# A change to a kernel

A Trainium2 kernel in raw Bass. Each change is traced through the code before it is run; then its result is given, and at the end why.

## The inputs

From the reference program:

~~~python
D_MODEL = 1024
BATCH = 1
SEQ = 512
DEPTH = 2
DEC_BATCH = 1
DEC_SEQ = 32
PAST_LEN = 1024
CHUNK = 64
N_MIXERS = 2
N_SB_LAYERS = (DEPTH + N_MIXERS - 1) // N_MIXERS
N_RW_LAYERS = DEPTH // N_MIXERS
SB_HEADS = 16
SB_HEAD_DIM = D_MODEL // SB_HEADS
Q_BLOCK = 128
RW_HEAD_DIM = 64
RW_HEADS = D_MODEL // RW_HEAD_DIM
RW_DECAY_LORA = max(32, int(round(1.8 * D_MODEL ** 0.5 / 32)) * 32)
RW_AAA_LORA = max(32, int(round(1.8 * D_MODEL ** 0.5 / 32)) * 32)
RW_MV_LORA = max(32, int(round(1.3 * D_MODEL ** 0.5 / 32)) * 32)
RW_GATE_LORA = max(32, int(round(0.6 * D_MODEL ** 0.8 / 32)) * 32)
RW_GN_EPS = 64e-5
N_MEM = 256
XA_HEADS = 4
XA_HEAD_DIM = D_MODEL // XA_HEADS
FFN_HIDDEN = ((8 * D_MODEL // 3 + 255) // 256) * 256
NORM_EPS = 1e-6
kernel_name = 'hybrid_stickbreak_rwkv7_stream'
~~~

The reference program's inputs, by name, type and shape:

~~~text
x_prompt: float32 [1, 512, 1024]
x_sample: float32 [1, 32, 1024]
mem_prompt: float32 [1, 256, 1024]
cache_sb_k: float32 [1, 1, 1024, 16, 64]
cache_sb_v: float32 [1, 1, 1024, 16, 64]
state_rwkv_wkv: float32 [1, 1, 16, 64, 64]
state_rwkv_shift: float32 [1, 1, 1024]
cache_mem_k: float32 [2, 1, 256, 4, 256]
cache_mem_v: float32 [2, 1, 256, 4, 256]
norm_mix: float32 [2, 1024]
norm_xattn: float32 [2, 1024]
norm_ffn: float32 [2, 1024]
norm_mem: float32 [2, 1024]
norm_final: float32 [1024]
sb_w_qkv: float32 [1, 1024, 3072]
sb_w_o: float32 [1, 1024, 1024]
rw_mu: float32 [1, 6, 1024]
rw_w_r: float32 [1, 1024, 1024]
rw_w_k: float32 [1, 1024, 1024]
rw_w_v: float32 [1, 1024, 1024]
rw_w_o: float32 [1, 1024, 1024]
rw_w0: float32 [1, 1024]
rw_w1: float32 [1, 1024, 64]
rw_w2: float32 [1, 64, 1024]
rw_a0: float32 [1, 1024]
rw_a1: float32 [1, 1024, 64]
rw_a2: float32 [1, 64, 1024]
rw_v0: float32 [0, 1024]
rw_v1: float32 [0, 1024, 32]
rw_v2: float32 [0, 32, 1024]
rw_g1: float32 [1, 1024, 160]
rw_g2: float32 [1, 160, 1024]
rw_k_k: float32 [1, 1024]
rw_k_a: float32 [1, 1024]
rw_r_k: float32 [1, 16, 64]
rw_lnx_w: float32 [1, 1024]
rw_lnx_b: float32 [1, 1024]
xa_w_q: float32 [2, 1024, 1024]
xa_w_kv: float32 [2, 1024, 2048]
xa_w_o: float32 [2, 1024, 1024]
ffn_w_gate_up: float32 [2, 1024, 5632]
ffn_w_down: float32 [2, 2816, 1024]
~~~

## The kernel

This version passes the check below. Parts that the changes do not touch are left out, as marked.

~~~python
from contextlib import ExitStack, contextmanager
import numpy as np
import concourse.bass as bass
from concourse import mybir
F32 = mybir.dt.float32
F32R = mybir.dt.float32r
I32 = mybir.dt.int32
BF16 = mybir.dt.bfloat16
ALU = mybir.AluOpType
ACT = mybir.ActivationFunctionType
AX_X = mybir.AxisListType.X
P = 128
D = 1024
KT = D // P
SEQ = 512
DEC = 32
T = SEQ + DEC
HALF = T // 2
PAST = 1024
NMEM = 256
HD = 64
PAIRS = D // P
XH = 4
FF = 2816
FT = FF // P
# ... lines 26 to 28 left out
L = 64
REGION = KT * T
RING = 4
UNIT_KT = 8
LORA = 64
# ... lines 34 to 40 stand in the diff
ROWS_B = [("rw_mu", 48), ("state_rwkv_shift", 8)]
class Job:
    def __init__(self, n, kt, src, moving=None, parts=None, kp=P, m=lambda u: P, slot=lambda u: u,
                 opens=lambda u: True, closes=lambda u: True, tokens=T, per=RING):
        self.n, self.src, self.moving, self.parts, self.kp, self.m = n, src, moving, parts, kp, m
        self.kt = kt if callable(kt) else lambda u: kt
        self.slot, self.opens, self.closes, self.tokens, self.per = slot, opens, closes, tokens, per
        self.bank = lambda q: 2 * q
        self.iters = n // per
        self.ready = None
        self.rounds = per // RING
# ... lines 52 to 54 left out
        self.base, self.splits, self.emptied = c.rounds, c.splits, list(c.emptied)
# ... lines 56 to 62 left out
def done(c, job, u, it=0):
    return c.unit_done[u % RING], it * job.rounds + (job.base + u // RING + 1)
def out_of(c, job, u, it=0):
    q = job.slot(u)
    return c.slot_emptied[q], it * len(job.closing(q)) + (job.emptied[q] + job.before(q, u) + 1)
# ... lines 68 to 72 left out
class Parts:
    def __init__(self, c, high, low, k=KT, t=T, high_at=0):
        self.high = c.region(high, k, t, high_at, F32R)
        self.full, self.low = c.region(low, k, t), c.region(low, k, t, dtype=F32R)
class Core:
    def __init__(self, nc, ctx, ins, outs):
        self.nc, self.ctx, self.ins, self.outs = nc, ctx, ins, outs
        self.base = self.base_of(nc)
        ctx.enter_context(nc.sbuf_tensor("arena", [P, 10 * REGION], F32))
# ... lines 82 to 87 stand in the diff
        self.weights_landed = [nc.alloc_semaphore(f"weights_landed{s}") for s in range(RING)]
        self.weights_high = [nc.alloc_semaphore(f"weights_high{s}") for s in range(RING)]
        self.weights_split = [nc.alloc_semaphore(f"weights_split{s}") for s in range(RING)]
        self.splits = 0
        self.unit_done = [nc.alloc_semaphore(f"unit_done{s}") for s in range(RING)]
        self.slot_emptied = [nc.alloc_semaphore(f"slot_emptied{s}") for s in range(RING)]
        self.rounds = 0
        for sem in self.slot_emptied:
# ... lines 96 to 105 left out
    def sem(self, name, primed=False):
        self.stage_sems.append(self.nc.alloc_semaphore(f"{name}_{self.stages}"))
        if primed:
            self.nc.sync.sem_inc(self.stage_sems[-1], PRIMED)
        return self.stage_sems[-1]
# ... lines 111 to 122 left out
    def tile(self, name, shape, dtype=F32):
        return self.ctx.enter_context(self.nc.sbuf_tensor(name, shape, dtype))
    def ring_words(self):
        return self.ring[:].rearrange("p s k n -> p (s k n)")
    def region(self, r, k=KT, t=T, at=0, dtype=F32):
        return self.flat(r, k * t, at, dtype).rearrange("p (k t) -> p k t", k=k)
    def flat(self, r, n, at=0, dtype=F32):
        a = r * REGION + at
        if (a, n, dtype) not in self.views:
            name = f"words_{a}_{n}" + ("_r" if dtype == F32R else "")
            self.views[a, n, dtype] = self.nc.alloc_sbuf_tensor_at(name, [P, n], dtype, offset=self.base + 4 * a, align_bytes=4)
        return self.views[a, n, dtype][:]
def take_high(c, high, full):
    return c.nc.vector.tensor_scalar(high, full, 1.0, None, ALU.mult)
def take_low(c, low, full, high):
    return c.nc.vector.tensor_tensor(low, full, high.bitcast(F32), ALU.subtract)
def load_unit(c, sp, job, it, u):
    s = u % RING
    sp.dma_start(c.ring[0:job.kp, s, 0:job.kt(u), 0:job.m(u)], job.src(it, u)).then_inc(c.weights_landed[s], 16)
def stream_weights(c, sp, job, nxt):
    base = job.base
# ... lines 144 to 155 left out
def multiply_unit(c, pe, job, it, u, x_ready=None, beside=None):
# ... lines 157 to 162 left out
    if job.ready and u in job.ready:
# ... lines 164 to 167 left out
        high, low = c.high_r[:, s % 2], c.ring_r[:, s]
        x_high, x_low = job.parts(u)
# ... lines 170 to 185 left out
def multiply_units(c, pe, job, norm=None):
# ... lines 187 to 193 left out
    full, low, high = c.ring[:, s, 0:n, :], c.ring_r[:, s, 0:n, :], c.high_r[:, s % 2, 0:n, :]
    dve.wait_ge(c.weights_landed[s], it * (16 * job.rounds) + 16 * (job.base + u // RING + 1))
    other = (s + 2) % RING
# ... lines 197 to 203 left out
def split_and_empty(c, dve, job, emits, beside=None, norm=None):
    per = job.per
# ... lines 206 to 229 left out
    for _ in range(n):
        c.nc.tensor.matmul(c.psum[:, bank, 0:P], c.ident[:], c.ones[:], start=True, stop=True)
class Split:
    def __init__(self, c, name, full, high, low):
        self.c, self.full, self.high_part, self.low_part = c, full, high, low
        self.high, self.low = c.sem(name + "_high"), c.sem(name + "_low")
# ... lines 236 to 252 left out
    def __init__(self, c, name, x, job, closing, gain=None, high=None, low=None):
        self.c, self.x, self.job, self.closing = c, x, job, closing
        self.gain, self.high_part, self.low_part = gain, high, low
        self.sq = [c.flat(9, T, at=i * T) for i in range(2)]
        self.total, self.inv, self.root = (c.flat(9, T, at=i * T) for i in (3, 4, 5))
        self.squared, self.totalled = c.sem(name + "_squared"), c.sem(name + "_totalled")
        self.high, self.low = c.sem(name + "_high"), c.sem(name + "_low")
        self.summed, self.meaned, self.inverted = (c.sem(name + x) for x in ("_summed", "_meaned", "_inverted"))
    def inverse(self):
        return self.inv.rearrange("p (a b) -> p a b", a=2)
    def add(self, dve, k):
        u, it = self.closing(k)
# ... lines 265 to 275 left out
    def take_low(self, dve, k):
        dve.wait_ge(self.high, k + 1)
        self.c.nc.vector.scalar_tensor_tensor(out=self.low_part[:, k, :], in0=self.x[:, k, :], scalar=self.gain[:, k:k + 1],
                                              in1=self.high_part[:, k, :].bitcast(F32), op0=ALU.mult, op1=ALU.subtract).then_inc(self.low, 1)
# ... lines 280 to 297 left out
        nc.scalar.activation(self.inv, self.root, ACT.Exp, scale=-0.5).then_inc(self.inverted, 1)
class Norm:
    def __init__(self, c, name, x, gain, parts, tokens=T):
        self.c, self.x, self.gain, self.parts, self.tokens = c, x, gain, parts, tokens
# ... lines 302 to 304 left out
        self.inv, self.root = c.flat(9, tokens, at=4 * T), c.flat(9, tokens, at=5 * T)
        self.squared, self.summed, self.gained = (c.sem(name + x) for x in ("_squared", "_summed", "_gained"))
        self.high, self.low = c.sem(name + "_high"), c.sem(name + "_low")
        self.meaned, self.rooted, self.inverted = (c.sem(name + x) for x in ("_meaned", "_rooted", "_inverted"))
    def inverse(self):
        return self.inv.rearrange("p (a b) -> p a b", a=self.nb) if self.nb > 1 else self.inv
# ... lines 311 to 348 left out
def project(c, job, nxt, by_vector, by_scalar, beside=None, norm=None, by_pool=None, starts=None):
# ... lines 350 to 390 left out
def halves(ap):
    return ap.rearrange("p o (a b) -> p (o a) b", a=2)
# ... lines 393 to 397 left out
def scaled_to(c, dst, norm, scale=1.0):
# ... lines 399 to 418 left out
    def __init__(self, c, name):
        self.nc, self.done, self.steps = c.nc, c.sem(name), 0
# ... lines 421 to 496 left out
class Vectors:
    def __init__(self, c):
        self.c = c
        self.stack = [c.flat(5, P), c.flat(5, P, at=P)[0:56, :]]
        self.landed, self.turned, self.copied = c.nc.alloc_semaphore("vectors_landed"), c.sem("vectors_turned"), c.sem("vectors_copied")
        c.columns = c.tile("vector_columns", [P, P + 56])
        c.vec, self.loads = {}, []
        for t, rows, base in ((self.stack[0], ROWS_A, 0), (self.stack[1], ROWS_B, P)):
# ... lines 505 to 512 left out
        for dst, src in self.loads[first:end]:
            sp.dma_start(dst, src).then_inc(self.landed, 16)
    def turn(self, pe, bank):
        c = self.c
        pe.wait_ge(self.landed, 16 * len(self.loads))
        c.nc.tensor.transpose(c.psum[:, bank, 0:P], self.stack[0], c.ident[:])
        c.nc.tensor.transpose(c.psum[:, bank, P:P + 56], self.stack[1], c.ident[0:56, 0:56]).then_inc(self.turned, 1)
# ... lines 520 to 526 left out
        self.diag, self.inv, self.high_part, self.low_part = diag, inv, high, low
        self.landed = [c.nc.alloc_semaphore(f"x_rows_landed{m}") for m in range(len(sources))]
        self.turned, self.copied, self.high, self.low = (c.sem("x_" + n) for n in ("turned", "copied", "high", "low"))
        self.squared, self.rooted, self.inverted, self.spread, self.summed, self.ready = (
            c.sem("x_" + n) for n in ("squared", "rooted", "inverted", "diagonal", "inverse_spread", "inverse_ready"))
        self.fills = [(m, k) for m in range(len(sources)) for k in (0, 4)]
    def inverse(self):
        return self.inv.rearrange("p (a b) -> p a b", a=2)
    def load(self, act):
        for m, src in enumerate(self.sources):
            act.dma_start(self.stage[0:src.shape[0], m, :], src).then_inc(self.landed[m], 16)
    def bank(self, i):
        return self.c.psum[:, 2 + i % 6, :]
# ... lines 540 to 560 left out
    def take_high(self, act, gain, k):
        act.wait_ge(self.copied, len(self.fills) - (1 if k < 4 else 0))
        self.c.nc.scalar.activation(self.high_part[:, k, :], self.x[:, k, :], ACT.Identity, scale=gain[:, k:k + 1]).then_inc(self.high, 1)
    def take_low(self, dve, gain, k):
        dve.wait_ge(self.high, k + 1)
        self.c.nc.vector.scalar_tensor_tensor(out=self.low_part[:, k, :], in0=self.x[:, k, :], scalar=gain[:, k:k + 1],
                                              in1=self.high_part[:, k, :].bitcast(F32), op0=ALU.mult, op1=ALU.subtract).then_inc(self.low, 1)
# ... lines 568 to 570 left out
        nc.scalar.activation(self.root, self.total, ACT.Ln, scale=1.0 / D, bias=self.c.eps[:, 0:1]).then_inc(self.rooted, 1)
        act.wait_ge(self.rooted, 1)
        nc.scalar.activation(self.inv_rows, self.root, ACT.Exp, scale=-0.5).then_inc(self.inverted, 1)
# ... lines 574 to 580 left out
        for m, src in enumerate(self.sources):
# ... lines 582 to 603 left out
    gain = c.vec["norm_mix"]
    def target(u):
        return u + KT if u < 2 * KT else u - 2 * KT
    def bank(f):
        return c.psum[:, 6 + f % 2, :]
# ... lines 609 to 695 left out
    def __init__(self, c, k_at, v_at):
        self.c = c
        self.k, self.v = ([t.rearrange("p (t n) -> p t n", t=PAST_TILES) for t in at] for at in (k_at, v_at))
        self.k_landed, self.v_landed = ([c.nc.alloc_semaphore(f"past_{x}_landed{i}") for i in range(2)] for x in "kv")
# ... lines 700 to 705 left out
def stick_breaking(c, q, k, v_rows, v_new, past, o, spaces, v_stored, nxt):
# ... lines 707 to 709 left out
    def part(n, dtypes=(F32,)):
# ... lines 711 to 720 left out
    sps, lows, highs = {}, {}, {}
    for u in ("x0", "x1", "y0", "y1"):
        sps[u], lows[u] = part(UNIT_WORDS[u], (F32, F32R))
        highs[u] = part(UNIT_WORDS[u], (F32R,))
# ... lines 725 to 738 left out
    capped, exp_taken, log_taken, sp_ready, sp_high, sp_split, summed, w_ready = (
        {u: c.sem(f"{x}_{u}") for u in units} for x in (
            "scores_capped", "exp_taken", "log_taken", "softplus_ready", "softplus_high", "softplus_split", "sums_added", "weights_ready"))
    suffix_added, suffix_taken = c.sem("suffix_added"), c.sem("suffix_taken")
    o_done, o_copied, so_done, so_copied = c.sem("o_done"), c.sem("o_copied"), c.sem("sample_o_done"), c.sem("sample_o_copied")
    with c.stage() as block:
# ... lines 745 to 887 left out
        def _(dve):
# ... lines 889 to 903 left out
            def low_part(u, p):
                dve.wait_ge(sp_high[u], p + 1)
                take_low(c, lows[u], sps[u], highs[u]).then_inc(sp_split[u], 1)
            def suffixes(p):
                for i in range(3):
# ... lines 909 to 913 left out
                    nc.vector.tensor_tensor(sps["s"][:, 0:n], sps["s"][:, 0:n], sps["s"][:, d:d + n], ALU.add).then_inc(suffix_added, 1)
                dve.wait_ge(sp_high["s"], p + 1)
                take_low(c, r_low, sps["s"][:, 0:PAIR_WORDS], r_high).then_inc(sp_split["s"], 1)
            def take_suffix(p):
                dve.wait_ge(summed["s"], p + 1)
                nc.vector.scalar_tensor_tensor(out=es[p % 2]["s"], in0=sps["s"], scalar=-HD ** 0.5, in1=zs["s"],
                                               op0=ALU.mult, op1=ALU.add).then_inc(suffix_taken, 1)
            def copy_sample(p):
                dve.wait_ge(so_done, p + 1)
                nc.vector.tensor_copy(o[:, p, SEQ:T], sample_out).then_inc(so_copied, 1)
            nc.vector.scalar_tensor_tensor(out=strict, in0=c.ident[:], scalar=HD ** 0.5, in1=c.later_r[:].bitcast(F32),
                                           op0=ALU.mult, op1=ALU.add).then_inc(strict_made, 1)
            for u in range(AHEAD):
                split_unit(c, dve, nxt, 0, u)
            for p in range(PAIRS):
                cap("x0", p)
                if p:
                    take_suffix(p - 1)
# ... lines 932 to 945 stand in the diff
                low_part("x1", p)
                softplus("y1", p)
                cap("s", p)
                low_part("y1", p)
# ... lines 950 to 954 left out
        def _(act):
# ... lines 956 to 961 left out
            def high_part(u, p):
                act.wait_ge(sp_ready[u], p + 1)
                nc.scalar.activation(highs[u], sps[u], ACT.Copy).then_inc(sp_high[u], 1)
# ... lines 965 to 1005 left out
class Memory:
    def __init__(self, c, name, source, gain, rows, junk, stats, high, low):
        self.c, self.source, self.gain, self.rows, self.junk = c, source, gain, rows, junk
        self.total, self.root, self.inv = (stats[:, 2 * i:2 * i + 2] for i in range(3))
        self.high_part, self.low_part = high, low
        self.landed, self.squared, self.rooted, self.inverted, self.scaled, self.turned, self.high, self.low = (
            c.sem(name + x) for x in ("_landed", "_squared", "_rooted", "_inverted", "_scaled", "_turned", "_high", "_low"))
        self.half_landed = [c.sem(name + f"_half_landed{m}") for m in range(NMEM // P)]
# ... lines 1014 to 1023 left out
        nc.scalar.activation(self.root, self.total, ACT.Ln, scale=1.0 / D, bias=self.c.eps[:, 0:1]).then_inc(self.rooted, 1)
        act.wait_ge(self.rooted, 1)
        nc.scalar.activation(self.inv, self.root, ACT.Exp, scale=-0.5).then_inc(self.inverted, 1)
# ... lines 1027 to 1040 left out
        nc.scalar.activation(self.root, self.total, ACT.Ln, scale=1.0 / D, bias=self.c.eps[:, 0:1]).then_inc(self.rooted, 1)
        act.wait_ge(self.rooted, 1)
        nc.scalar.activation(self.inv, self.root, ACT.Exp, scale=-0.5).then_inc(self.inverted, 1)
# ... lines 1044 to 1059 left out
    def take_high(self, act, g):
        act.wait_ge(self.turned, g + 1)
        for k in (2 * g, 2 * g + 1):
            self.c.nc.scalar.activation(self.high_part[:, k, :], self.tile(k), ACT.Identity, scale=self.gain[:, k:k + 1]).then_inc(self.high, 1)
    def take_low(self, dve, g):
        dve.wait_ge(self.high, 2 * g + 2)
        for k in (2 * g, 2 * g + 1):
            self.c.nc.vector.scalar_tensor_tensor(out=self.low_part[:, k, :], in0=self.tile(k), scalar=self.gain[:, k:k + 1],
                                                  in1=self.high_part[:, k, :].bitcast(F32), op0=ALU.mult, op1=ALU.subtract).then_inc(self.low, 1)
def mix_and_query(c, name, layer, o, kv, xq, nxt, mem, norm, kv_out, kv_rows, q_out, cached, s_kt, stored, split=None):
    nc = c.nc
    for job in (xq, kv):
# ... lines 1072 to 1182 left out
def cross_attention(c, name, q, kv, kv_rows, s_kt, s_v, o, scratch, rows_stored, nxt):
# ... lines 1184 to 1186 left out
    QT = SEQ // P
# ... lines 1188 to 1199 left out
    neg_max, total, inverse = (part(XH, QT) for _ in range(3))
# ... lines 1201 to 1209 left out
    def bank(g, b):
        return c.psum[:, 2 * (g % SETS) + b, :]
# ... lines 1212 to 1239 left out
            def turn(g):
                pe.wait_ge(scaled, QT * (g + 1))
                for m in range(MT):
                    for i in range(QT):
                        last = tr(bank(g, m)[:, i * P:(i + 1) * P], prob[g % SETS][:, i, m * P:(m + 1) * P], c.ident[:])
                    last.then_inc(turned, 1)
# ... lines 1246 to 1379 left out
class Finish:
    def __init__(self, c, name, x, down, closing, gain, scaled, rows, last_rows, small, outs):
        self.c, self.x, self.down, self.closing, self.gain = c, x, down, closing, gain
# ... lines 1383 to 1385 left out
        self.root, self.inv = small[:, 0:8], small[:, 8:16]
# ... lines 1387 to 1390 left out
    def bank(self, g):
        return 6 + (g in (2, 3))
# ... lines 1393 to 1427 left out
    def turn(self, pe, k):
        pe.wait_ge(self.scaled, k + 1)
        if k:
            pe.wait_ge(self.copied, 5 * k)
        for g, (t0, n) in enumerate(self.groups):
            last = self.c.nc.tensor.transpose(self.turned_rows(g), self.y[k % 2][:, t0:t0 + n], self.c.ident[:])
        last.then_inc(self.turned, 1)
# ... lines 1435 to 1438 left out
    def sum_total(self, pe):
        pe.wait_ge(self.totalled, KT - 2)
        pe.wait_ge(*out_of(self.c, self.down, *self.closing(KT - 2)))
        for g, (t0, n) in enumerate(self.groups):
            self.c.nc.tensor.matmul(self.c.psum[0:n, 0, 8 * g:8 * g + 8], self.total[:, t0:t0 + n], self.c.ones[:, 0:8], start=g == 0, stop=False,
                                    skip_group_check=True)
# ... lines 1445 to 1482 left out
class LowRank:
    def __init__(self, c, h):
# ... lines 1485 to 1489 left out
        self.landed, self.scaled = c.nc.alloc_semaphore("low_rank_landed"), c.nc.alloc_semaphore("low_rank_scaled")
    def load(self, sp):
        for t, name in zip((*self.first, self.first_g), ("rw_w1", "rw_a1", "rw_g1")):
            sp.dma_start(t, self.c.ins[name][0].rearrange("(k p) m -> p k m", p=P)).then_inc(self.landed, 16)
    def scale(self, pool):
        pool.wait_ge(self.landed, 48)
        for lane, m in enumerate((1, 4)):
            mu = self.c.vec["rw_mu"][:, m * KT:(m + 1) * KT].rearrange("p (k o) -> p k o", o=1).broadcast_to([P, KT, LORA])
            self.c.nc.gpsimd.tensor_tensor(self.mixed[lane], self.first[lane], mu, ALU.mult).then_inc(self.scaled, 1)
    def out(self, lane, b):
        return self.c.psum[self.lanes[lane], 2 * lane + b, 0:HALF]
    def of_rows(self, pe, n, ready):
        pe.wait_ge(ready, n + 1)
        for b in range(2):
            for lane in range(2):
                self.c.nc.tensor.matmul(self.out(lane, b), self.first[lane][:, n, :], self.h[:, n, b * HALF:(b + 1) * HALF],
                                               start=n == 0, stop=False)
    def of_shift(self, pe, xx, n):
        for b in range(2):
            for lane in range(2):
# ... lines 1510 to 1547 stand in the diff
                tail.store(sp, halved)
        @block.tensor
        def _(pe):
            def sum_norm(k):
                if k == 1:
                    pe.wait_ge(c.slot_emptied[3], up.emptied[3])
                    norm.tensor(pe)
            for u in range(o.per):
                multiply_unit(c, pe, o, 0, u)
            for u in range(RING):
# ... lines 1558 to 1570 stand in the diff
                keep_clock(c, 0, 6)
                pe.wait_ge(low_rank.landed, 48)
# ... lines 1573 to 1582 stand in the diff
        @block.gpsimd
        def _(pool):
            norm.pool(pool)
            if low_rank:
                low_rank.scale(pool)
            tail.pool(pool)
        @block.scalar
        def _(act):
# ... lines 1591 to 1601 stand in the diff
                if not nxt and k < KT - 1:
                    tail.keep(act, k)
            tail.take_root(act)
            if not nxt:
                tail.divide_by_scalar(act, halved)
        @block.vector
        def _(dve):
            for u in range(o.per):
                norm.add(dve, u)
                if u + AHEAD < o.per:
                    split_unit(c, dve, o, 0, u + AHEAD)
                else:
                    split_unit(c, dve, up, 0, u + AHEAD - o.per)
# ... lines 1615 to 1638 stand in the diff
                else:
# ... lines 1640 to 1645 stand in the diff
                dve.wait_ge(tail.inverted, 1)
                for k in range(KT):
                    nc.vector.scalar_tensor_tensor(out=out[:, k, :], in0=tail.x[:, k, :], scalar=tail.gain[:, k:k + 1], in1=tail.inv,
                                                   op0=ALU.mult, op1=ALU.mult).then_inc(scaled, 1)
# ... lines 1650 to 1653 left out
class Mix:
    def __init__(self, c, name, h, xx, m, parts):
        self.c, self.h, self.xx, self.m, self.parts = c, h, xx, m, parts
        self.mixed, self.high, self.low = c.sem(name + "_mixed"), c.sem(name + "_high"), c.sem(name + "_low")
    def mix(self, dve, k):
        at = self.m * KT + k
        self.c.nc.vector.scalar_tensor_tensor(out=self.parts.full[:, k, :], in0=self.xx[:, k, :], scalar=self.c.vec["rw_mu"][:, at:at + 1],
                                              in1=self.h[:, k, :], op0=ALU.mult, op1=ALU.add).then_inc(self.mixed, 1)
    def take_high(self, act, k):
        act.wait_ge(self.mixed, k + 1)
        self.c.nc.scalar.activation(self.parts.high[:, k, :], self.parts.full[:, k, :], ACT.Copy).then_inc(self.high, 1)
    def take_low(self, dve, k):
        dve.wait_ge(self.high, k + 1)
        take_low(self.c, self.parts.low[:, k, :], self.parts.full[:, k, :], self.parts.high[:, k, :]).then_inc(self.low, 1)
# ... lines 1668 to 1975 left out
    def words(n):
        for w in free:
            if w[1] >= n:
                at = w[2]
                w[1] -= n
                w[2] += n
                return w[0][:, at:at + n]
        raise AssertionError("no space")
# ... lines 1984 to 2262 left out
            def turn(q, x, t):
                for j in range(2):
                    done = tr(c.psum[:, 4 * q + 2 * x + j, 0:P], t[:, 2 * j:2 * j + 2, :].rearrange("p a n -> p (a n)"), c.ident[:])
                return done
# ... lines 2267 to 2530 left out
    def take_high(self, act, p):
        act.wait_ge(self.full, p + 1)
        self.c.nc.scalar.activation(self.parts.high[:, p, :], self.parts.full[:, p, :], ACT.Copy).then_inc(self.high, 1)
# ... lines 2534 to 2544 left out
    def take_low(self, dve, p):
        dve.wait_ge(self.high, p + 1)
        take_low(self.c, self.parts.low[:, p, :], self.parts.full[:, p, :], self.parts.high[:, p, :]).then_inc(self.low, 1)
# ... lines 2548 to 2704 left out
def build(nc, ins, outs):
    with ExitStack() as ctx:
# ... lines 2707 to 2715 left out
        hidden = Parts(c, 5, 2, k=FT)
# ... lines 2717 to 2722 left out
        gated = c.region(9, k=2, at=6 * T)
        w_qkv = ins["sb_w_qkv"][0]
        def square_job(w, high, low):
            return Job(KT, KT, columns(w), parts=lambda u: (high, low), per=KT, slot=lambda u: u % 3)
        def kv_job(layer):
            return Job(2 * KT, KT, columns(ins["xa_w_kv"][layer]), parts=lambda u: mem_parts[layer], tokens=NMEM,
# ... lines 2729 to 2735 stand in the diff
            cuts = [0, 8, 15, FT]
            def part(u):
                return tuple(t[:, cuts[u % 3]:cuts[u % 3 + 1], :] for t in (hidden.high, hidden.low))
            return Job(3 * KT, lambda u: cuts[u % 3 + 1] - cuts[u % 3],
# ... lines 2740 to 2766 left out
        def attend_memory(layer, o_job, split, nxt, gain, gn=None):
# ... lines 2768 to 2782 left out
            if nxt:
                tail = Follow(c, n + "_out_norm", x, jobs["down"], last_part(layer), gain)
            else:
                y_rows = outs["y_prompt"][0].rearrange("(g p) d -> g p d", p=P)
                tail = Finish(c, n + "_out", x, jobs["down"], last_part(layer), gain, [c.flat(1, T, at=i * T) for i in range(2)], c.region(8, k=4, t=D),
# ... lines 2788 to 2822 left out
def kernel(**inputs):
# ... lines 2824 to 2829 left out
    for name in _INS:
        a = _np.ascontiguousarray(inputs[name])
        arrays[f"in_{name}_dram"] = a
        ins[name] = nc.dram_tensor(f"in_{name}_dram", a.shape, _mybir.dt.from_np(a.dtype), kind="ExternalInput").ap()
    for name, shape in _OUTS:
        outs[name] = nc.dram_tensor(f"out_{name}_dram", shape, _mybir.dt.float32, kind="ExternalOutput").ap()
# ... lines 2836 to 2838 left out
~~~

## The check

Each version is built for the chip and then run in the instruction-level simulator with its race detector on. The run must end, and the outputs must be finite and agree with the reference within bounds. A version can fail by a data race, a semaphore race, a deadlock, NaN or inf, wrong values, a read of memory that it has not written, or a refusal by the build. The simulator fills memory that was never written with NaN and refuses most reads of bytes that still belong to an earlier tile. The race detector takes semaphore waits and drains, with what follows from them, as order. Queue order serves between TensorE's matmuls and transposes, except in the row-tile case below; on another engine it does not order a compute instruction's write after an earlier compute instruction's read, whatever the distance. It also counts as data races, when nothing orders them, two engines on one PSUM bank and 32-partition quadrant, reads included; two matmuls from different row tiles of one tiling mode into one bank and quadrant; and two Pool instructions in which different Q7 cores both read or both write the same 16 partitions, the cores being counted from each operand's start partition. A wait on an engine's compute instruction covers its earlier compute instructions. Most reads of SBUF or PSUM bytes last written under another tensor's name are refused, padding included.

## Change 1, to the kernel above

~~~diff
--- before.py
+++ after.py
@@ -34,7 +34,7 @@
 GATE = 160
 GK = GATE // 2
 AHEAD = 2
-SEMS_KEPT = 60
+SEMS_KEPT = 50
 PRIMED = 1
 ROWS_A = [("norm_mix", 16), ("norm_xattn", 16), ("norm_ffn", 16), ("norm_mem", 16), ("norm_final", 8),
           ("rw_w0", 8), ("rw_a0", 8), ("rw_k_k", 8), ("rw_k_a", 8), ("rw_r_k", 8), ("rw_lnx_w", 8), ("rw_lnx_b", 8)]
@@ -82,6 +82,7 @@
         self.views = {}
         self.ring, self.ring_r = self.aliased("weight_ring", [P, RING, UNIT_KT, P])
         self.high, self.high_r = self.aliased("weights_high", [P, 2, UNIT_KT, P])
+        self.sum_high = ctx.enter_context(nc.sbuf_tensor("sum_high", [P, 3, 4, P], F32R))
         self.psum = ctx.enter_context(nc.psum_tensor("psum", [P, 8, 512], F32))
         self.stages = 0
         self.stage_sems = []
@@ -932,14 +933,14 @@
                 cap("x1", p)
                 softplus("x0", p)
                 cap("y0", p)
-                if p:
-                    copy_sample(p - 1)
                 low_part("x0", p)
                 dve.wait_ge(low_turned, p + 1)
                 if p:
                     dve.wait_ge(scored["s"], p)
                 nc.vector.tensor_copy(past_kt[:, 0:512], c.psum[:, 7, :]).then_inc(past_kt_lo, 1)
                 softplus("y0", p)
+                if p:
+                    copy_sample(p - 1)
                 softplus("x1", p)
                 cap("y1", p)
                 low_part("y0", p)
@@ -1510,38 +1511,241 @@
                 last = self.c.nc.tensor.matmul(self.out(lane, b), self.mixed[lane][:, n, :], xx[:, n, b * HALF:(b + 1) * HALF],
                                                start=False, stop=n == KT - 1)
         return last
+class SevenProducts:
+    FIRST = 2
+    T_ORDER = ("t1", "t2", "t3", "t4")
+    X = {"a11": "b11", "a12": "b21", "s4": "b22", "a22": "t4", "s1": "t1", "s2": "t2", "s3": "t3"}
+    PLACE = {"a11": (0, 0), "a12": (0, 4), "s3": (1, 0), "a22": (1, 4)}
+    def __init__(self, c, name, x, gain, high, low, up, hidden, gated, norm, whole):
+        self.whole = whole
+        self.c, self.x, self.gain, self.up, self.hidden, self.gated, self.norm = c, x, gain, up, hidden, gated, norm
+        q, w = 4 * HALF, 4 * P
+        self.t_full, self.x_parts = {}, {}
+        for i, t in enumerate(("t1", "t2", "t3", "t4")):
+            self.t_full[t] = c.region(5, 4, HALF, (2 * i + 1) * q)
+            self.x_parts[t] = (c.region(5, 4, HALF, 2 * i * q, F32R), c.region(5, 4, HALF, (2 * i + 1) * q, F32R))
+        for b, k, h in (("b11", 0, 0), ("b21", 4, 0), ("b22", 4, 1)):
+            self.x_parts[b] = tuple(part[:, k:k + 4, h * HALF:(h + 1) * HALF] for part in (high, low))
+        self.b12 = c.region(2, 4, HALF, (FT - 2) * T)
+        self.sum_at = {"s1": [8 * q] * 2, "s2": [8 * q + w] * 2, "s4": [8 * q + 2 * w, 8 * q + 3 * w]}
+        self.highs = {"a11": c.high_r[:, 0, 0:4], "a12": c.high_r[:, 0, 4:8], "s3": c.high_r[:, 1, 0:4], "a22": c.high_r[:, 1, 4:8],
+                      "s1": c.sum_high[:, 0], "s2": c.sum_high[:, 1], "s4": c.sum_high[:, 2]}
+        self.snap = [[c.flat(9, HALF, at=(2 * i + b) * HALF) for b in range(2)] for i in range(3)]
+        self.summed = {s: c.sem(f"{name}_{s}_summed") for s in ("s1", "s2", "s3", "s4")}
+        self.high_taken = {s: c.sem(f"{name}_{s}_high") for s in self.X}
+        self.low_taken = {s: c.sem(f"{name}_{s}_low") for s in self.X}
+        self.multiplied = {s: c.sem(f"{name}_{s}_multiplied") for s in ("a11", "s1", "s2", "s3", "s4")}
+        self.snapped = [c.sem(f"{name}_snapped{i}") for i in range(3)]
+        self.added = {s: c.sem(f"{name}_{s}_added") for s in ("c11", "c12", "c21", "c22")}
+        self.gate_scaled, self.up_scaled = c.sem(name + "_gate_scaled"), c.sem(name + "_up_scaled")
+        self.apart, self.b12_ready = c.sem(name + "_tokens_apart"), c.sem(name + "_b12_ready")
+        self.t_ready = {t: c.sem(f"{name}_{t}_ready") for t in self.t_full}
+        self.t_high, self.t_low = c.sem(name + "_t_high"), c.sem(name + "_t_low")
+    def landed(self, n, i):
+        u = 2 * n + i
+        return self.c.weights_landed[u % RING], 16 * (self.up.base + u // RING + 1)
+    def done(self, s, n):
+        if s in ("a12", "a22"):
+            u = 2 * n + (s == "a22")
+            return self.c.unit_done[u % RING], self.up.base + u // RING + 1
+        return self.multiplied[s], n - self.FIRST + 1
+    def words(self, s, n, dtype=F32):
+        if s in self.PLACE:
+            i, k = self.PLACE[s]
+            ring = self.c.ring_r if dtype == F32R else self.c.ring
+            return ring[:, (2 * n + i) % RING, k:k + 4, :]
+        return self.c.flat(5, 4 * P, self.sum_at[s][n % 2], dtype).rearrange("p (k n) -> p k n", k=4)
+    def bank(self, s, n):
+        if s == "a12":
+            return 4
+        return 2 * (n % 2) + (s in ("s1", "s4"))
+    def psum(self, s, n):
+        return self.c.psum[:, self.bank(s, n), 0:HALF]
+    def token_difference(self, dve):
+        dve.wait_ge(*out_of(self.c, self.norm.job, KT - 1))
+        self.c.nc.vector.tensor_tensor(self.t_full["t1"], self.x[:, 0:4, HALF:T], self.x[:, 0:4, 0:HALF], ALU.subtract).then_inc(self.apart, 1)
+    def scale_b12(self, act):
+        for k in range(4):
+            self.c.nc.scalar.activation(self.b12[:, k, :], self.x[:, k, HALF:T], ACT.Identity, scale=self.gain[:, k:k + 1]).then_inc(self.b12_ready, 1)
+    def scale_t1(self, act):
+        act.wait_ge(self.apart, 1)
+        for k in range(4):
+            t = self.t_full["t1"][:, k, :]
+            self.c.nc.scalar.activation(t, t, ACT.Identity, scale=self.gain[:, k:k + 1]).then_inc(self.t_ready["t1"], 1)
+    def x_less(self, dve, t, h, other, ready):
+        dve.wait_ge(ready, 4)
+        for k in range(4):
+            self.c.nc.vector.scalar_tensor_tensor(out=self.t_full[t][:, k, :], in0=self.x[:, 4 + k, h * HALF:(h + 1) * HALF],
+                                                  scalar=self.gain[:, 4 + k:5 + k], in1=other[:, k, :],
+                                                  op0=ALU.mult, op1=ALU.subtract).then_inc(self.t_ready[t], 1)
+    def take_t_high(self, act, t):
+        act.wait_ge(self.t_ready[t], 4)
+        self.c.nc.scalar.activation(self.x_parts[t][0], self.t_full[t], ACT.Copy).then_inc(self.t_high, 1)
+    def take_t_low(self, dve, t):
+        dve.wait_ge(self.t_high, self.T_ORDER.index(t) + 1)
+        if t in ("t1", "t2"):
+            dve.wait_ge(self.t_ready["t2" if t == "t1" else "t4"], 4)
+        take_low(self.c, self.x_parts[t][1], self.t_full[t], self.x_parts[t][0]).then_inc(self.t_low, 1)
+    def sum(self, dve, s, n):
+        nc, k = self.c.nc, n - self.FIRST
+        a11, a12, a21, a22 = (self.words(q, n) for q in ("a11", "a12", "s3", "a22"))
+        if s == "s1":
+            dve.wait_ge(*self.landed(n, 1))
+            if k:
+                dve.wait_ge(*self.done("s1", n - 1))
+            nc.vector.tensor_tensor(self.words("s1", n), a21, a22, ALU.add).then_inc(self.summed["s1"], 1)
+        elif s == "s3":
+            dve.wait_ge(*self.landed(n, 0))
+            dve.wait_ge(self.summed["s1"], k + 1)
+            nc.vector.tensor_tensor(a21, a11, a21, ALU.subtract).then_inc(self.summed["s3"], 1)
+        elif s == "s2":
+            if k:
+                dve.wait_ge(*self.done("s2", n - 1))
+            nc.vector.tensor_tensor(self.words("s2", n), self.words("s1", n), a11, ALU.subtract).then_inc(self.summed["s2"], 1)
+        else:
+            dve.wait_ge(self.summed["s2"], k + 1)
+            if k >= 2:
+                dve.wait_ge(*self.done("s4", n - 2))
+            nc.vector.tensor_tensor(self.words("s4", n), a12, self.words("s2", n), ALU.subtract).then_inc(self.summed["s4"], 1)
+    def take_high(self, act, s, n):
+        if s in ("a11", "a12"):
+            act.wait_ge(*self.landed(n, 0))
+        elif s == "a22":
+            act.wait_ge(*self.landed(n, 1))
+        else:
+            act.wait_ge(self.summed[s], n - self.FIRST + 1)
+        if n > self.FIRST:
+            act.wait_ge(*self.done(s, n - 1))
+        elif s in ("a11", "a12"):
+            act.wait_ge(*done(self.c, self.up, 2))
+        elif s in ("s3", "a22"):
+            act.wait_ge(*done(self.c, self.up, 3))
+        self.c.nc.scalar.activation(self.highs[s], self.words(s, n), ACT.Copy).then_inc(self.high_taken[s], 1)
+    def take_low(self, dve, s, n):
+        dve.wait_ge(self.high_taken[s], n - self.FIRST + 1)
+        if s in ("s1", "a11"):
+            dve.wait_ge(self.summed["s2"], n - self.FIRST + 1)
+            dve.wait_ge(self.summed["s3"], n - self.FIRST + 1)
+        elif s in ("s2", "a12"):
+            dve.wait_ge(self.summed["s4"], n - self.FIRST + 1)
+        take_low(self.c, self.words(s, n, F32R), self.words(s, n), self.highs[s]).then_inc(self.low_taken[s], 1)
+    def multiply(self, pe, s, n):
+        nc, k, x = self.c.nc, n - self.FIRST, self.X[s]
+        pe.wait_ge(self.low_taken[s], k + 1)
+        if k == 0 and x in self.T_ORDER:
+            pe.wait_ge(self.t_low, self.T_ORDER.index(x) + 1)
+        if s == "a11" and k < 2:
+            pe.wait_ge(*out_of(self.c, self.up, k))
+        if s == "a11" and k >= 2:
+            pe.wait_ge(self.added["c21"], k - 1)
+        if s == "s1" and k >= 2:
+            pe.wait_ge(self.added["c12"], k - 1)
+        if s == "s2":
+            pe.wait_ge(self.snapped[0], k + 1)
+        if s == "a12" and k == 0:
+            pe.wait_ge(*out_of(self.c, self.up, 2))
+        if s == "a12" and k:
+            pe.wait_ge(self.added["c11"], k)
+        if s == "s3":
+            pe.wait_ge(self.snapped[1], k + 1)
+        if s == "a22":
+            pe.wait_ge(self.snapped[2], k + 1)
+        if s == "s4":
+            pe.wait_ge(self.added["c22"], k + 1)
+        low, high = self.words(s, n, F32R), self.highs[s]
+        x_high, x_low = self.x_parts[x]
+        opens = s in ("a11", "s1", "a12")
+        for j in range(4):
+            for i, (w, v) in enumerate(((high, x_high), (high, x_low), (low, x_high))):
+                last = nc.tensor.matmul(self.psum(s, n), w[:, j, :], v[:, j, :], start=opens and j == 0 and i == 0,
+                                        stop=j == 3 and i == 2, skip_group_check=True)
+        last.then_inc(self.done(s, n)[0], 1)
+    def snapshot(self, act, i, n):
+        s, reader = (("a11", "c11"), ("s2", "c12"), ("s3", "c22"))[i]
+        act.wait_ge(*self.done(s, n))
+        if n >= self.FIRST + 2:
+            act.wait_ge(self.added[reader], n - self.FIRST - 1)
+        self.c.nc.scalar.activation(self.snap[i][n % 2], self.psum(s, n), ACT.Copy).then_inc(self.snapped[i], 1)
+    def gate_half(self, dve, s, n):
+        i, product, h = {"c11": (0, "a12", 0), "c12": (1, "s4", 1)}[s]
+        dve.wait_ge(*self.done(product, n))
+        dve.wait_ge(self.snapped[i], n - self.FIRST + 1)
+        dve.wait_ge(self.whole, n - 1)
+        self.c.nc.vector.tensor_tensor(self.gated[:, n % 2, h * HALF:(h + 1) * HALF], self.psum(product, n), self.snap[i][n % 2],
+                                       ALU.add).then_inc(self.added[s], 1)
+    def scale_gate(self, dve, n):
+        dve.wait_ge(self.added["c11"], n - self.FIRST + 1)
+        dve.wait_ge(self.added["c12"], n - self.FIRST + 1)
+        g = self.gated[:, n % 2, :]
+        self.c.nc.vector.tensor_tensor(g, g, self.norm.inv, ALU.mult).then_inc(self.gate_scaled, 1)
+    def up_second(self, dve, n):
+        dve.wait_ge(*self.done("s1", n))
+        dve.wait_ge(self.snapped[2], n - self.FIRST + 1)
+        self.c.nc.vector.tensor_tensor(self.hidden.full[:, n, HALF:T], self.psum("s1", n), self.snap[2][n % 2], ALU.add).then_inc(self.added["c22"], 1)
+    def up_first(self, dve, n):
+        dve.wait_ge(*self.done("a22", n))
+        self.c.nc.vector.tensor_tensor(self.hidden.full[:, n, 0:HALF], self.psum("a22", n), self.norm.inv[:, 0:HALF],
+                                       ALU.mult).then_inc(self.added["c21"], 1)
+    def scale_up_second(self, dve, n):
+        dve.wait_ge(self.added["c22"], n - self.FIRST + 1)
+        u = self.hidden.full[:, n, HALF:T]
+        self.c.nc.vector.tensor_tensor(u, u, self.norm.inv[:, HALF:T], ALU.mult).then_inc(self.up_scaled, 1)
 def feed_forward(c, name, o, up, down, nxt, norm, tail, hidden, gated, out, low_rank=None):
     nc = c.nc
     for job in (up, down) + ((nxt,) if nxt else ()):
         job.begin(c)
+        if job is up:
+            c.rounds += 2 * FT // RING - 1
+    first, last_tile = SevenProducts.FIRST, FT - 1
     silu_taken, multiplied, high, low, scaled = (c.sem(name + x) for x in (
         "_silu_taken", "_multiplied", "_hidden_high", "_hidden_low", "_scaled"))
+    seven = SevenProducts(c, name, norm.x, norm.gain, norm.high_part, norm.low_part, up, hidden, gated, norm, multiplied)
     down.ready = {0: (low, 8), 1: (low, 15), 2: (low, FT)}
     def two(ap):
         return ap.rearrange("p (a b) -> p a b", a=2)
-    def gate(it, i):
-        nc.vector.wait_ge(*done(c, up, 2 * i, it))
+    def gate(i):
+        nc.vector.wait_ge(*done(c, up, 2 * i))
         nc.vector.tensor_tensor(two(gated[:, i, :]), c.psum[:, 4 * i:4 * i + 2, 0:HALF], norm.inverse(),
                                 ALU.mult).then_inc(c.slot_emptied[2 * i], 1)
-    def multiply(it, i):
-        full, tile_high, tile_low = (t[:, bass.ds(it * 2 + i, 1), :] for t in (hidden.full, hidden.high, hidden.low))
-        nc.vector.wait_ge(*done(c, up, 2 * i + 1, it))
-        nc.vector.tensor_tensor(halves(full), c.psum[:, 4 * i + 2:4 * i + 4, 0:HALF], norm.inverse(),
+    def scale_up(i):
+        nc.vector.wait_ge(*done(c, up, 2 * i + 1))
+        nc.vector.tensor_tensor(halves(hidden.full[:, i:i + 1, :]), c.psum[:, 4 * i + 2:4 * i + 4, 0:HALF], norm.inverse(),
                                 ALU.mult).then_inc(c.slot_emptied[2 * i + 1], 1)
-        nc.vector.wait_ge(*out_of(c, up, 2 * i + 1, it))
-        nc.vector.wait_ge(silu_taken, it * 2 + (i + 1))
-        nc.vector.tensor_tensor(full, full, gated[:, i:i + 1, :], ALU.mult).then_inc(multiplied, 1)
-        nc.vector.wait_ge(multiplied, it * 2 + (i + 1))
-        take_high(c, tile_high, full).then_inc(high, 1)
-        nc.vector.wait_ge(high, it * 2 + (i + 1))
-        take_low(c, tile_low, full, tile_high).then_inc(low, 1)
+    def multiply(dve, n):
+        if n < first:
+            dve.wait_ge(*out_of(c, up, 2 * n + 1))
+        else:
+            dve.wait_ge(seven.added["c21"], n - first + 1)
+            dve.wait_ge(seven.up_scaled, n - first + 1)
+        dve.wait_ge(silu_taken, n + 1)
+        full = hidden.full[:, n, :]
+        nc.vector.tensor_tensor(full, full, gated[:, n % 2, :], ALU.mult).then_inc(multiplied, 1)
+    def silu(act, n):
+        if n < first:
+            act.wait_ge(*out_of(c, up, 2 * n))
+        else:
+            act.wait_ge(seven.gate_scaled, n - first + 1)
+        nc.scalar.activation(gated[:, n % 2, :], gated[:, n % 2, :], ACT.Silu).then_inc(silu_taken, 1)
+    def hidden_high(act, n):
+        act.wait_ge(multiplied, n + 1)
+        act.wait_ge(*seven.done(("s1", "s2", "s3", "a22", "s4", "s4")[n // 4], last_tile))
+        nc.scalar.activation(hidden.high[:, n, :], hidden.full[:, n, :], ACT.Copy).then_inc(high, 1)
+    def hidden_low(dve, n):
+        dve.wait_ge(high, n + 1)
+        take_low(c, hidden.low[:, n, :], hidden.full[:, n, :], hidden.high[:, n, :]).then_inc(low, 1)
     halved = c.sem(name + "_halved")
     with c.stage() as block:
         @block.sync
         def _(sp):
             stream_weights(c, sp, o, up)
-            stream_weights(c, sp, up, down)
+            for w in range(RING, 2 * FT):
+                sp.wait_ge(c.unit_done[w % RING], up.base + w // RING)
+                sp.dma_start(c.ring[:, w % RING], up.src(w // RING, w % RING)).then_inc(c.weights_landed[w % RING], 16)
+            for u in range(RING):
+                sp.wait_ge(c.unit_done[u], down.base)
+                load_unit(c, sp, down, 0, u)
             if low_rank:
+                sp.wait_ge(*seven.done("s4", last_tile))
                 low_rank.load(sp)
             stream_weights(c, sp, down, nxt)
             if not nxt:
@@ -1558,13 +1762,27 @@
                 if u == 3:
                     pe.wait_ge(norm.meaned, 1)
                 multiply_unit(c, pe, up, 0, u, norm.low if u == 0 else None, sum_norm if u == 1 else None)
-            with pe.Fori(1, up.iters) as it:
-                for u in range(RING):
-                    multiply_unit(c, pe, up, it, u)
+            for n in range(first, FT):
+                for s in ("a11", "s1", "s2", "a12", "s3"):
+                    seven.multiply(pe, s, n)
+                if n > first:
+                    seven.multiply(pe, "s4", n - 1)
+                seven.multiply(pe, "a22", n)
+            seven.multiply(pe, "s4", last_tile)
+            for it in range(down.iters):
+                for u in range(down.per):
+                    if it == 0 and u == 0:
+                        pe.wait_ge(seven.added["c21"], FT - first - 1)
+                        pe.wait_ge(seven.added["c12"], FT - first - 1)
+                    if it == 0 and u == 3:
+                        pe.wait_ge(seven.added["c21"], FT - first)
+                        pe.wait_ge(seven.added["c12"], FT - first)
+                    if it == 0 and u == 6:
+                        pe.wait_ge(seven.added["c11"], FT - first)
+                    multiply_unit(c, pe, down, it, u)
+                    if not nxt and u >= 3 and u % 3 == 0:
+                        tail.turn(pe, u // 3 - 1)
             if nxt:
-                with pe.Fori(0, down.iters) as it:
-                    for u in range(down.per):
-                        multiply_unit(c, pe, down, it, u)
                 pe.wait_ge(*out_of(c, down, *tail.closing(KT // 2)))
                 keep_clock(c, 0, 10)
                 tail.tensor(pe)
@@ -1573,10 +1791,6 @@
                 for n in range(KT):
                     low_rank.of_rows(pe, n, scaled)
             else:
-                for u in range(down.per):
-                    multiply_unit(c, pe, down, 0, u)
-                    if u >= 3 and u % 3 == 0:
-                        tail.turn(pe, u // 3 - 1)
                 tail.sum_total(pe)
                 tail.sum_last(pe)
                 tail.turn(pe, KT - 1)
@@ -1591,11 +1805,40 @@
             for k in range(KT):
                 norm.scalar(act, k)
             nc.scalar.preload_act_table_set("natural_log_exp_and_others")
+            seven.scale_b12(act)
+            seven.scale_t1(act)
             norm.take_root(act)
-            with act.Fori(0, up.iters) as it:
-                for i in range(2):
-                    act.wait_ge(*out_of(c, up, 2 * i, it))
-                    nc.scalar.activation(gated[:, i, :], gated[:, i, :], ACT.Silu).then_inc(silu_taken, 1)
+            silu(act, 0)
+            for t in ("t1", "t2", "t3", "t4"):
+                seven.take_t_high(act, t)
+            for s in ("a11", "s1", "s2", "a12"):
+                seven.take_high(act, s, first)
+            silu(act, 1)
+            seven.take_high(act, "s3", first)
+            for n in range(first, FT):
+                seven.snapshot(act, 0, n)
+                if n - 2 >= first:
+                    silu(act, n - 2)
+                seven.take_high(act, "a22", n)
+                seven.snapshot(act, 1, n)
+                seven.take_high(act, "s4", n)
+                if n < last_tile:
+                    seven.take_high(act, "a11", n + 1)
+                else:
+                    for j in range(4):
+                        hidden_high(act, j)
+                seven.snapshot(act, 2, n)
+                if n < last_tile:
+                    for s in ("s1", "s2", "a12", "s3"):
+                        seven.take_high(act, s, n + 1)
+            for j in range(4, 8):
+                hidden_high(act, j)
+            silu(act, FT - 2)
+            for j in range(8, 16):
+                hidden_high(act, j)
+            silu(act, FT - 1)
+            for j in range(16, FT):
+                hidden_high(act, j)
             nc.scalar.preload_act_table_set("natural_log_exp_and_others")
             for k in range(KT):
                 tail.scalar(act, k)
@@ -1615,24 +1858,73 @@
                 if u >= 1:
                     norm.take_low(dve, u - 1)
             norm.take_low(dve, KT - 1)
+            seven.token_difference(dve)
             split_unit(c, dve, up, 0, 2)
             dve.wait_ge(norm.inverted, 1)
-            gate(0, 0)
+            gate(0)
             split_unit(c, dve, up, 0, 3)
-            multiply(0, 0)
-            with dve.Fori(1, up.iters) as it:
-                split_unit(c, dve, up, it, 0)
-                gate(it - 1, 1)
-                split_unit(c, dve, up, it, 1)
-                multiply(it - 1, 1)
-                split_unit(c, dve, up, it, 2)
-                gate(it, 0)
-                split_unit(c, dve, up, it, 3)
-                multiply(it, 0)
+            scale_up(0)
+            seven.x_less(dve, "t2", 1, seven.t_full["t1"], seven.t_ready["t1"])
+            multiply(dve, 0)
+            seven.x_less(dve, "t3", 1, seven.b12, seven.b12_ready)
+            dve.wait_ge(seven.t_ready["t2"], 4)
+            seven.x_less(dve, "t4", 0, seven.t_full["t2"], seven.t_ready["t2"])
+            seven.take_t_low(dve, "t1")
+            seven.take_t_low(dve, "t2")
+            for s in ("s1", "s3", "s2", "s4"):
+                seven.sum(dve, s, first)
+            seven.take_t_low(dve, "t3")
+            gate(1)
+            seven.take_low(dve, "a11", first)
+            seven.take_low(dve, "s1", first)
+            seven.take_low(dve, "s2", first)
+            seven.take_low(dve, "a12", first)
+            seven.take_t_low(dve, "t4")
+            scale_up(1)
+            seven.take_low(dve, "s3", first)
+            multiply(dve, 1)
+            for n in range(first, last_tile):
+                seven.sum(dve, "s1", n + 1)
+                seven.sum(dve, "s3", n + 1)
+                seven.sum(dve, "s2", n + 1)
+                seven.take_low(dve, "a22", n)
+                seven.gate_half(dve, "c11", n)
+                seven.take_low(dve, "s4", n)
+                seven.take_low(dve, "a11", n + 1)
+                seven.up_second(dve, n)
+                seven.take_low(dve, "s1", n + 1)
+                if n > first:
+                    seven.gate_half(dve, "c12", n - 1)
+                seven.sum(dve, "s4", n + 1)
+                if n > first:
+                    seven.scale_gate(dve, n - 1)
+                seven.take_low(dve, "s2", n + 1)
+                seven.up_first(dve, n)
+                seven.take_low(dve, "a12", n + 1)
+                seven.scale_up_second(dve, n)
+                seven.take_low(dve, "s3", n + 1)
+                if n > first:
+                    multiply(dve, n - 1)
+            seven.take_low(dve, "a22", last_tile)
+            seven.gate_half(dve, "c11", last_tile)
+            seven.take_low(dve, "s4", last_tile)
+            for j in range(4):
+                hidden_low(dve, j)
+            seven.up_second(dve, last_tile)
             split_unit(c, dve, down, 0, 0)
-            gate(up.iters - 1, 1)
+            seven.gate_half(dve, "c12", last_tile - 1)
+            seven.scale_gate(dve, last_tile - 1)
+            for j in range(4, 8):
+                hidden_low(dve, j)
+            seven.up_first(dve, last_tile)
+            seven.scale_up_second(dve, last_tile)
+            multiply(dve, last_tile - 1)
             split_unit(c, dve, down, 0, 1)
-            multiply(up.iters - 1, 1)
+            seven.gate_half(dve, "c12", last_tile)
+            seven.scale_gate(dve, last_tile)
+            for j in range(8, 16):
+                hidden_low(dve, j)
+            multiply(dve, last_tile)
             for n in range(down.n):
                 if n % 3 == 2:
                     tail.add(dve, n // 3)
@@ -1640,6 +1932,9 @@
                     dve.wait_ge(*done(c, down, n % down.per, n // down.per))
                 if n + AHEAD < down.n:
                     split_unit(c, dve, down, (n + AHEAD) // down.per, (n + AHEAD) % down.per)
+                if n == 0:
+                    for j in range(16, FT):
+                        hidden_low(dve, j)
             if nxt:
                 for u in range(AHEAD):
                     split_unit(c, dve, nxt, 0, u)
@@ -2729,7 +3024,7 @@
                        per=2 * KT, slot=lambda u: u % (3 - layer))
         def up_job(layer):
             w = ins["ffn_w_gate_up"][layer].rearrange("(k p) m -> p k m", p=P)
-            return Job(2 * FT, KT, lambda it, u: w[:, :, bass.ds(it * (2 * P) + (u // 2) * P + (u % 2) * FF, P)],
+            return Job(RING, KT, lambda it, u: w[:, :, (it * (2 * P) + (u // 2) * P + (u % 2) * FF):(it * (2 * P) + (u // 2) * P + (u % 2) * FF) + P],
                        parts=lambda u: (ff_high, ff_low))
         def down_job(layer):
             w = ins["ffn_w_down"][layer].rearrange("(k p) m -> p k m", p=P)
~~~

### Trace

1. The hunks, in order.
 - `SEMS_KEPT` goes from 60 to 50.
 - `sum_high`, [128, 3, 4, 128] F32R, adds 6144 bytes per partition.
 - `copy_sample(p - 1)` moves behind the bank 7 copy and `softplus("y0", p)`.
 - `SevenProducts` adds views in regions 2, 5 and 9, uses of the ring and `high_r`, PSUM banks 0 to 4, and 40 semaphores.
 - `feed_forward` runs tiles 0 and 1 as before and tiles 2 to 21 as seven half products, with all five queues rewritten.
 - `up_job` becomes four units with plain slices.

2. Space. Arena 10·4352·4 = 174080, ring 16384, high 8192, `sum_high` 6144: 204800 of about 212992 bytes. `vector_columns` takes 736, and `ident`, `ones` and `later_r` are small. Some tiles are declared in omitted lines, so the total stays open with about 8,000 bytes for them and the tiles just named.

3. Algebra. Is the recombination right?
 - S1=A21+A22, S3=A11−A21, S2=S1−A11, S4=A12−S2. T1=B12−B11, T2=B22−T1, T3=B22−B12, and T4 here is B21−T2.
 - Bank 2(n%2) holds P1, then +S2T2 (U2), then +S3T3 (U3), then +A22T4, which is C21 with the flipped sign absorbed. The next bank holds S1T1, then +S4B22.
 - `gate_half` gives C11 = A12B21+P1 and C12 = (P5+P3)+U2. `up_second` gives P5+U3 = C22. All four are correct. Gain is in both B and T, and the inverse norm multiplies every half afterwards.

4. Ring and DMA. Unit w=2n+i has `up.src(w // RING, w % RING)`: it·2+u//2 = n, and the up column is offset by FF. The DMA for w waits `unit_done >= base + w//4`, which is unit w−4 complete. For n=2, units 4 and 5 need units 0 and 1; for the last, w=43 needs unit 39. a12 and a22 increment `unit_done`, and a11 and s3 of the same slots come earlier on TensorE. `c.rounds += 10` plus one gives 11 rounds, so down's first loads wait for units 40 to 43.

5. In-place sums and splits. Can a low write beat a read?
 - s3 overwrites a21 after `summed["s1"]`.
 - Low a11 and low s1 wait for s2 and s3; low s2 and low a12 wait for s4.
 - Low a22 has no such line of its own, but `sum("s3", n)` already waited on `summed["s1"]` on VectorE, which covers the read of a22.
 - ACT's reads are covered by `high_taken`.
 - No F32 name is read after its F32R write: t1's low waits for t2 and t2's low waits for t4, the last readers of those full words. Every read here has a writer under its own name.

6. High buffers. The first a11/a12 wait for `done(up, 2)` and s3/a22 for `done(up, 3)`; later ones wait for their product of n−1. `sum_high` has no earlier use in the stage, and later writes wait the same way. s1 and s2 words wait for their previous product, and s4 alternates two places with a wait on n−2. Closed.

7. PSUM.
 - n=2 uses banks 0,1 after `out_of(up, 0)`; n=3 uses 2,3 after `out_of(up, 1)`; bank 4 waits for `out_of(up, 2)`.
 - n=10, k=8: a11 waits c21≥7, tile 8, right; s1 waits c12≥7, tile 8, right; a12 waits c11≥8, tile 9, right.
 - s2, s3 and a22 wait for snapshots 0, 1 and 2; s4 waits for `added["c22"]`. So no reader shares a bank with a write.
 - Bits: `start` falls only on the first matmul of a11, s1 and a12, each in its own bank. The Trainium skill's PSUM page says such a first matmul clears the bank's bits and later ones add, and a synchronised read of a partial sum is allowed.

8. Snap words. Six halves fill region 9 words 0 to 3T; `total` is at 3T, `inv` at 4T, `gated` at 6T. The square buffers at 0 and T were consumed before the activations of `take_root`, through `totalled` and `summed`. Snapshot n waits for the reader of n−2. The tail's squares follow `silu(FT-1)`, whose `gate_scaled` wait covers VectorE's snap reads.

9. Region 5. t1 to t4 lie over hidden.high tiles 0-3, 4-7, 8-11, 12-15; the sums end at 10752 words, inside tile 19. `hidden_high` waits for the last s1, s2, s3, a22, s4, s4 by n//4, exactly the readers. b12 covers hidden.full tiles 20 and 21; its read for t3 precedes `t_high` 3, waited on by `take_t_low("t3")`, long before tile 20. Earlier owners of regions 2 and 5 are set in omitted lines; `token_difference` waits for all of o.

10. Gating. c11(n) waits `whole >= n-1`, so multiply(n−2) has finished with `gated[n%2]`. At n=2 that is 1 and at n=3 it is 2, both issued before. `scale_gate` waits for both halves, silu for `gate_scaled`, and multiply for c21, `up_scaled` and silu. In-place reads are covered.

11. Deadlock, start. VectorE's gate(0) frees silu(0), then the t highs; t2, t3 and t4 come before `take_t_low("t1")`. Sums precede gate(1), which needs only `done(up, 2)`; silu(1) follows ACT's a12 high, and low s3 and multiply(1) follow it. No circle.

12. Deadlock, middle n=10.
 - VectorE sums s1,s3,s2(11) need s1(10) and s2(10); s2(10) needs snapshot 0, which ACT does first.
 - ACT high s4(10) needs s4(9), behind s3(10), which needs snapshot 1(10), issued earlier on ACT, and low s3(10) from trip 9.
 - s4(9) needs c22(9), also trip 9.
 - multiply(9) in VectorE trip 10 needs silu(9), which ACT runs in trip 11 after snapshot 0(11). a11(11) needs low a11(11), already issued, and a22(10), which needs low a22(10) and snapshot 2(10). Scale_gate(9) is issued. It moves.

13. Deadlock, end. n=20: multiply(19) needs silu(19) in ACT trip 21, present. Then hidden_high 0-3 needs s1(21), and hidden_low 0-3 precedes `up_second(21)`, which needs snapshot 2(21) behind those highs. silu(20) comes after highs 4-7 and before multiply(20); silu(21) after highs 8-15, whose lows precede multiply(21). Down unit 0 needs 8 lows, c21≥19 and c12≥19, all issued before the wait for its completion. Lows 16-21 follow at n==0, while unit 2 waits on FT. No circle.

14. Down's banks. Tile 20 used 0,1, tile 21 used 2,3, and a12 used 4. The waits at u=0, 3 and 6 fit slots taken in threes, as the closing at n%3==2 suggests; the slot function is omitted. Splits of units 0 and 1 reuse high buffers after units 42 and 43, if the omitted lines wait on `other` as its name says.

15. Low rank loads now wait for the last s4, the last reader of b22, which runs after unit 43. This is the wait that the new late product requires. Its addresses are omitted.

16. `copy_sample`. It still waits `so_done >= p` and increments `so_copied`. A circle would need TensorE to want `so_copied` before `low_turned` of the same pair; its lines are omitted. The semaphore trimming around `SEMS_KEPT` is omitted as well.

17. Weighing. No printed line yields a fault. The riskiest access is the in-place low of a22 over words that the s1 sum read, closed by `dve.wait_ge(self.summed["s1"], k + 1)` in the s3 sum; next is the late s4 with b22, closed by the low rank wait. The remaining doubt lies in the moved sample copy, space and semaphore trimming. The forecast is a pass.

Verdict before the run: it passes the check (chance of passing: 80 in 100).

### Result

The version passed the check. It also gave the right result on a Trainium2 chip.

## Why change 1 passed

A near version failed with a data race:

~~~text
RaceCondition: Single-core race (core 0)
WRITE(words_42432_1088_84) without proper synchronization with prior op READ(words_42432_1088_84) which is DVE instruction #825, but this WRITE is only synchronized with DVE instructions through #822.
Prior Instruction I-11943 : DVE TensorTensor wait:S[xa0_silu_taken_5]>=20 out=[dt.float32@words_8704_11968_70_set+10336:[[11968, 128], [1, 544]]] in=[dt.float32@words_8704_11968_70_set+10336:[[11968, 128], [1, 544]], dt.float32@words_42432_1088_84_set+544:[[1088, 128], [1, 544]]] op=AluOpType.mult  update:S[xa0_multiplied_5]++1
[cut]
~~~

From that version to this one:

~~~diff
--- before.py
+++ after.py
@@ -1517,5 +1517,6 @@
     X = {"a11": "b11", "a12": "b21", "s4": "b22", "a22": "t4", "s1": "t1", "s2": "t2", "s3": "t3"}
     PLACE = {"a11": (0, 0), "a12": (0, 4), "s3": (1, 0), "a22": (1, 4)}
-    def __init__(self, c, name, x, gain, high, low, up, hidden, gated, norm):
+    def __init__(self, c, name, x, gain, high, low, up, hidden, gated, norm, whole):
+        self.whole = whole
         self.c, self.x, self.gain, self.up, self.hidden, self.gated, self.norm = c, x, gain, up, hidden, gated, norm
         q, w = 4 * HALF, 4 * P
@@ -1670,4 +1671,5 @@
         dve.wait_ge(*self.done(product, n))
         dve.wait_ge(self.snapped[i], n - self.FIRST + 1)
+        dve.wait_ge(self.whole, n - 1)
         self.c.nc.vector.tensor_tensor(self.gated[:, n % 2, h * HALF:(h + 1) * HALF], self.psum(product, n), self.snap[i][n % 2],
                                        ALU.add).then_inc(self.added[s], 1)
@@ -1698,5 +1700,5 @@
     silu_taken, multiplied, high, low, scaled = (c.sem(name + x) for x in (
         "_silu_taken", "_multiplied", "_hidden_high", "_hidden_low", "_scaled"))
-    seven = SevenProducts(c, name, norm.x, norm.gain, norm.high_part, norm.low_part, up, hidden, gated, norm)
+    seven = SevenProducts(c, name, norm.x, norm.gain, norm.high_part, norm.low_part, up, hidden, gated, norm, multiplied)
     down.ready = {0: (low, 8), 1: (low, 15), 2: (low, FT)}
     def two(ap):
~~~

The easiest place to break is the reuse of a `gated` slot on VectorE. `gate_half` writes `self.gated[:, n % 2, ...]`, which `multiply(dve, n - 2)` read on the same queue. The rule comes from the check's description: queue order on VectorE does not order a write after an earlier read.

Here `dve.wait_ge(self.whole, n - 1)` orders them. `whole` is `multiplied`, so for tile 21 it waits for 20, meaning the products of tiles 0 to 19 are complete.

The near version lacks that wait. Its message names a read waiting for `silu_taken` at 20, which is `multiply(dve, 19)`, with slot offset 544, which is `gated[:, 1]`. The write is likely `seven.gate_half(dve, "c11", last_tile)`, the first write to that slot afterwards.

Earlier tiles were covered incidentally. In the trips, `sum("s3", n + 1)` waits for `summed["s1"]`, raised by a VectorE compute instruction behind `multiply`, and a wait on an engine's compute instruction covers its earlier compute instructions. After the last trip no sum remains, so only tile 21 is exposed. The message agrees: synchronisation reaches #822, the read is #825. The near version on the chip: not run.

The trace in hindsight. The forecast was right. Step 10 decided it: it quoted `whole >= n-1` and tied it to `multiply(n−2)`, the very order that the near version lacked. One clause is false: step 1 says that all five queues were rewritten, but the diff leaves the `@block.gpsimd` body of `feed_forward` as it was, so four were; nothing later rests on it. Recounted: 40 semaphores, 204800 bytes, the sums ending at word 10752, and the waits at n=10 for tiles 8, 8 and 9. Step 17 ranked the a22 low write as riskiest; the near run shows the `gated` reuse was the fragile place, though step 10 had closed it. Steps 2, 9, 14, 15 and 16 leaned on omitted tiles, regions, slots, addresses and TensorE lines. The pass settles space, semaphore trimming and the sample copy for the check.

To carry over. When a loop over two alternating slots is unrolled with a separate last trip, check that each in-queue write on VectorE is still behind a wait that covers the slot's last reader, or an explicit drain, because a wait that covered it by chance inside the loop may be missing in the tail.
